# A change to a kernel

A Trainium2 kernel in Tile. Each change is traced through the code before it is run; then its result is given, and at the end why.

## The inputs

From the reference program:

~~~python
D_MODEL = 1024
BATCH = 1
SEQ = 128
DEPTH = 2
DEC_BATCH = 1
DEC_SEQ = 512
PAST_LEN = 128
GRID_W = 64
N_MIXERS = 2
N_CONV_LAYERS = (DEPTH + 1) // 2
N_SSD_LAYERS = DEPTH // 2
CONV_WIDTH = 2 * D_MODEL
CONV_K = 31
SSD_INNER = 2 * D_MODEL
SSD_HEAD_DIM = 64
SSD_HEADS = SSD_INNER // SSD_HEAD_DIM
SSD_GROUPS = 4
D_STATE = 128
SSD_CONV_K = 5
CHUNK = 128
XBC_DIM = SSD_INNER + 2 * SSD_GROUPS * D_STATE
SSD_PROJ_DIM = SSD_INNER + XBC_DIM + 2 * SSD_HEADS
EPS = 1e-6
kernel_name = 'conv_ssd_hybrid_diffusion_step'
_drawn_inputs = setup_inputs
def setup_inputs(seed: int = 0) -> dict:
    key = jax.random.key(seed)
    ks = jax.random.split(key, 32)
    f32 = jnp.float32
    nc, ns = N_CONV_LAYERS, N_SSD_LAYERS
    def nrm(k, shape, s):
        return jax.random.normal(k, shape, f32) * s
    def dt_bias(k):
        dt = jnp.exp(jax.random.uniform(k, (ns, SSD_HEADS), f32, math.log(1e-3), math.log(1e-1)))
        return dt + jnp.log(-jnp.expm1(-dt))
    state_shape = (DEC_BATCH, ns, SSD_HEADS, SSD_HEAD_DIM, D_STATE)
    return {
        'x_prompt': nrm(ks[0], (BATCH, SEQ, D_MODEL), 1.0),
        'x_sample': nrm(ks[1], (DEC_BATCH, DEC_SEQ, D_MODEL), 1.0),
        'state_fwd': nrm(ks[2], state_shape, 0.5),
        'state_bwd': nrm(ks[3], state_shape, 0.5),
        'c': nrm(ks[4], (DEC_BATCH, D_MODEL), 1.0),
        'c_ctx': nrm(ks[5], (D_MODEL,), 1.0),
        'ada_w': nrm(ks[6], (DEPTH, D_MODEL, 3 * D_MODEL), 0.5 * D_MODEL ** -0.5),
        'ada_b': nrm(ks[7], (DEPTH, 3 * D_MODEL), 0.02),
        'norm_g': 1.0 + nrm(ks[8], (DEPTH, D_MODEL), 0.1),
        'conv_w_in': nrm(ks[9], (nc, D_MODEL, 3 * CONV_WIDTH), D_MODEL ** -0.5),
        'conv_b_in': nrm(ks[10], (nc, 3 * CONV_WIDTH), 0.02),
        'conv_w_dw': nrm(ks[11], (nc, CONV_K, CONV_WIDTH), CONV_K ** -0.5),
        'conv_b_dw': nrm(ks[12], (nc, CONV_WIDTH), 0.02),
        'conv_ln_g': 1.0 + nrm(ks[13], (nc, CONV_WIDTH), 0.1),
        'conv_ln_b': nrm(ks[14], (nc, CONV_WIDTH), 0.02),
        'conv_w_out': nrm(ks[15], (nc, CONV_WIDTH, D_MODEL), CONV_WIDTH ** -0.5),
        'ssd_w_in': nrm(ks[16], (ns, D_MODEL, SSD_PROJ_DIM), D_MODEL ** -0.5),
        'ssd_w_conv': nrm(ks[17], (ns, SSD_CONV_K, XBC_DIM), SSD_CONV_K ** -0.5),
        'ssd_b_conv': nrm(ks[18], (ns, XBC_DIM), 0.02),
        'ssd_dt_bias_f': dt_bias(ks[19]),
        'ssd_dt_bias_b': dt_bias(ks[20]),
        'ssd_a_log_f': jnp.log(jax.random.uniform(ks[21], (ns, SSD_HEADS), f32, 1.0, 16.0)),
        'ssd_a_log_b': jnp.log(jax.random.uniform(ks[22], (ns, SSD_HEADS), f32, 1.0, 16.0)),
        'ssd_d': 1.0 + nrm(ks[23], (ns, SSD_HEADS), 0.1),
        'ssd_norm_g': 1.0 + nrm(ks[24], (ns, SSD_INNER), 0.1),
        'ssd_w_out': nrm(ks[25], (ns, SSD_INNER, D_MODEL), SSD_INNER ** -0.5),
        'final_norm_g': 1.0 + nrm(ks[26], (D_MODEL,), 0.1),
    }
def setup_inputs(seed=0):
    import zlib
    import numpy as np
    out = dict(_drawn_inputs(seed))
    spreads = {}
    factors = {'conv_b_in': 8.0, 'conv_b_dw': 6.715, 'conv_ln_b': 8.0, 'ssd_d': 5.682}
    for name, (base, spread) in spreads.items():
        noise = np.random.default_rng([zlib.crc32(name.encode()), seed]).standard_normal(out[name].shape)
        drawn = base * np.exp(spread * noise) if base else spread * noise
        out[name] = jnp.asarray(drawn.astype(out[name].dtype))
    for name, factor in factors.items():
        out[name] = (out[name] * factor).astype(out[name].dtype)
    return out
~~~

## The kernel

This version passes the check below. Parts that the changes do not touch are left out, as marked.

~~~python
from contextlib import ExitStack
import concourse.bass as bass
import concourse.tile as tile
from concourse import mybir
from concourse._compat import with_exitstack
F32 = mybir.dt.float32
F32R = mybir.dt.float32r
I32 = mybir.dt.int32
AF = mybir.ActivationFunctionType
ALU = mybir.AluOpType
P = 128
NT = 640
NP = 128
HN = 320
KD = 8
EPS = 1e-6
CK = 31
NH = 32
NG = 4
PW = 642
_C = {}
_n = 0
# ... lines 23 to 29 left out
NCST = _n
@with_exitstack
def trunk(ctx: ExitStack, tc: tile.TileContext, a: dict):
    nc = tc.nc
    PSUM = bass.MemoryType.PSUM
    gp = ctx.enter_context(tc.tile_pool(name="gp", bufs=1))
    dr = ctx.enter_context(tc.tile_pool(name="dr", bufs=1, space=bass.MemoryType.DRAM))
    V, S, G, T = nc.vector, nc.scalar, nc.gpsimd, nc.tensor
    cst = gp.tile([P, NCST], F32, name="cst")
    nc.sync.dma_start(out=cst, in_=a["cst"])
    def c(name, i=0, n=1):
        o = _C[name][0] + i
        return cst[:, o : o + n]
    eye = c("eye", 0, 128)
    ones = gp.tile([P, P], F32, name="ones")
    V.memset(ones, 1.0)
    epsb = gp.tile([P, 1], F32, name="epsb")
    V.memset(epsb, EPS)
    x = []
    for k in range(KD):
        t = gp.tile([P, NT], F32, name=f"x{k}")
        nc.sync.dma_start(out=t, in_=a["x"][:, k, :])
        x.append(t)
    def split_w(src, n, sub, pool=gp, bufs=(2, 3, 3)):
        wf = pool.tile([P, 1024], F32, tag="wf", bufs=bufs[0], name="wf")
        nc.sync.dma_start(out=wf[:, :n], in_=src)
        wh = pool.tile([P, 1024], F32R, tag="wh", bufs=bufs[1], name="wh")
        S.copy(out=wh[:, :n], in_=wf[:, :n])
        wl = pool.tile([P, 1024], F32R, tag="wl", bufs=bufs[2], name="wl")
        sub.tensor_sub(out=wl[:, :n], in0=wf[:, :n], in1=wh[:, :n].bitcast(F32))
        return wh, wl
    sc32 = gp.tile([P, KD, 2], F32, name="sc32")
    S.activation(out=sc32, in_=c("cond", 0, 16).rearrange("p (k c) -> p k c", c=2), func=AF.Silu)
    scr = gp.tile([P, KD, 4], F32R, name="scr")
    S.copy(out=scr[:, :, 0:2], in_=sc32)
    V.tensor_sub(out=scr[:, :, 2:4], in0=sc32, in1=scr[:, :, 0:2].bitcast(F32))
    mod = [gp.tile([P, 24, 2], F32, name=f"mod{l}") for l in range(2)]
    def ada_block(l, q, ptile, sub, **kw):
        ps = ptile("ada_ps")
        for kh in range(2):
            wh, wl = split_w(a["w_ada"][l, q, kh], 1024, sub, **kw)
            for k4 in range(4):
                k = kh * 4 + k4
                T.matmul(ps[0:4, 0:256], lhsT=scr[:, k, :], rhs=wh[:, k4 * 256 : k4 * 256 + 256], start=k == 0, stop=False)
                T.matmul(ps[0:4, 0:256], lhsT=scr[:, k, :], rhs=wl[:, k4 * 256 : k4 * 256 + 256], start=False, stop=k == 7)
        row = gp.tile([4, 256], F32, tag="ada_row", bufs=1, name="ada_row")
        V.tensor_copy(out=row, in_=ps[0:4, 0:256])
        ps2 = ptile("ada_ps2")
        for j in range(2):
            T.matmul(ps2[:, 2 * j : 2 * j + 2], lhsT=row[:, j * 128 : j * 128 + 128], rhs=c("sel", 0, 2)[0:4, :], start=True, stop=True)
        for j in range(2):
            V.tensor_scalar(out=mod[l][:, 2 * q + j, :], in0=ps2[:, 2 * j : 2 * j + 2], scalar1=c("ada_b", 24 * l + 2 * q + j), scalar2=None, op0=ALU.add)
    gsc = [gp.tile([P, KD, 2], F32, name=f"gsc{l}") for l in range(2)]
    def ada_scale(l, k):
        V.tensor_scalar(out=gsc[l][:, k, :], in0=mod[l][:, 8 + k, :], scalar1=1.0, scalar2=c(f"ng{l}", k), op0=ALU.add, op1=ALU.mult)
    def dense(ps, wh, wl, wcol, hi, lo, k, first, last):
        ws, wls = wh[:, wcol : wcol + 128], wl[:, wcol : wcol + 128]
        for n, (w, h) in enumerate(((ws, hi), (ws, lo), (wls, hi))):
            for b in range(2):
                T.matmul(ps[b][:, 0:HN], lhsT=w, rhs=h[:, b * HN : b * HN + HN], start=first and n == 0, stop=last and n == 2)
    def dense_all(ps, wh, wl, tiles, wofs):
        nk = len(tiles)
        for b in range(2):
            for k, (hi, lo) in enumerate(tiles):
                ws, wls = wh[:, wofs[k] : wofs[k] + 128], wl[:, wofs[k] : wofs[k] + 128]
                for n, (w, t) in enumerate(((ws, hi), (ws, lo), (wls, hi))):
                    T.matmul(ps[b][:, 0:HN], lhsT=w, rhs=t[:, b * HN : b * HN + HN], start=k == 0 and n == 0, stop=k == nk - 1 and n == 2)
    SEGS = ((0, 0, 0, 128), (0, 128, 1, 192), (1, 0, 1, 320))
    def rms_rstd(tiles, ptile, ttile):
        acc = ttile("rms_acc")
        S.activation(out=acc, in_=tiles[0], func=AF.Square)
        for k in range(1, KD):
            sq = ttile("rms_sq")
            S.activation(out=sq, in_=tiles[k], func=AF.Square)
            V.tensor_add(out=acc, in0=acc, in1=sq)
        rs = ttile("rms_rs")
        for b in range(2):
            ps = ptile("rms_ps")
            T.matmul(ps[:, 0:HN], lhsT=ones, rhs=acc[:, b * HN : b * HN + HN], start=True, stop=True)
            S.activation(out=rs[:, b * HN : b * HN + HN], in_=ps[:, 0:HN], func=AF.Sqrt, scale=1.0 / 1024, bias=epsb)
            V.reciprocal(out=rs[:, b * HN : b * HN + HN], in_=rs[:, b * HN : b * HN + HN])
        return rs
    def hbuf(name, dt=F32R):
        return gp.tile([P, NT], dt, tag="hT", bufs=16, name=name)
    def modulate(l, k, rs, ttile):
        t = ttile("modt")
        V.tensor_mul(out=t, in0=x[k], in1=rs)
        V.tensor_scalar(out=t[:, 0:NP], in0=t[:, 0:NP], scalar1=gsc[l][:, k, 0:1], scalar2=mod[l][:, k, 0:1], op0=ALU.mult, op1=ALU.add)
        V.tensor_scalar(out=t[:, NP:NT], in0=t[:, NP:NT], scalar1=gsc[l][:, k, 1:2], scalar2=mod[l][:, k, 1:2], op0=ALU.mult, op1=ALU.add)
        hi, lo = hbuf("h_hi"), hbuf("h_lo")
        S.copy(out=hi, in_=t)
        V.tensor_sub(out=lo, in0=t, in1=hi.bitcast(F32))
        return hi, lo
    first = {}
    h = []
    pa_ctx = ExitStack()
    pp = pa_ctx.enter_context(tc.tile_pool(name="l0ps", bufs=1, space=PSUM))
    def pada(name):
        return pp.tile([P, 512], F32, tag="ada", bufs=2, name=name)
    def mm(name):
        return [pp.tile([P, 512], F32, tag="mm", bufs=4, name=f"{name}{b}") for b in range(2)]
    with tc.tile_pool(name="sp", bufs=1) as sp:
        def stt(name):
            return sp.tile([P, NT], F32, tag="st", bufs=6, name=name)
        rs0 = rms_rstd(x, pada, stt)
        first = [(g, mm(f"u{g}_")) for g in (16, 0)]
# ... lines 136 to 147 left out
    with tc.tile_pool(name="l0", bufs=1) as lp:
        def cs(name, dt=F32):
            return lp.tile([P, NT], dt, tag="cs", bufs=32, name=name)
        vp = []
        for i in range(4):
            t = lp.tile([P, 158], F32, name=f"vp{i}")
            G.memset(t, 0.0)
            vp.append(t)
        s1 = lp.tile([P, NT], F32, name="s1")
        s2 = lp.tile([P, NT], F32, name="s2")
        def in_tile(mt):
            ps = mm(f"u{mt}_")
            wh, wl = split_w(a["w_in1"][mt], 1024, G)
            dense_all(ps, wh, wl, h, [k * 128 for k in range(KD)])
            return ps
        cv = [None] * 16
        def gate(i, psg, psa):
            sg = lp.tile([P, NT], F32, tag="tm", bufs=2, name="sg")
            for b in range(2):
                S.activation(out=sg[:, b * HN : b * HN + HN], in_=psg[b][:, 0:HN], func=AF.Sigmoid, bias=c("b_in", 16 + i))
            v = lp.tile([P, 512], F32, tag="v", bufs=3, name="v")
            vq = vp[i % 4]
            ba = c("b_in", i)
            V.scalar_tensor_tensor(out=vq[:, 15:143], in0=psa[0][:, 0:128], scalar=ba, in1=sg[:, 0:128], op0=ALU.add, op1=ALU.mult)
            V.scalar_tensor_tensor(out=v[:, 0:192], in0=psa[0][:, 128:320], scalar=ba, in1=sg[:, 128:320], op0=ALU.add, op1=ALU.mult)
            V.scalar_tensor_tensor(out=v[:, 192:512], in0=psa[1][:, 0:320], scalar=ba, in1=sg[:, 320:640], op0=ALU.add, op1=ALU.mult)
            return v, vq
        def conv(i, v, vq):
            def w(tap):
                return c("w_dw", i * CK + tap)
            acc = pp.tile([P, 512], F32, tag="cva", bufs=2, name="cva")
            S.activation(out=acc, in_=v, func=AF.Identity, scale=w(15), bias=c("b_dw", i))
            a3 = acc.rearrange("p (r w) -> p r w", w=64)
            v3 = v.rearrange("p (r w) -> p r w", w=64)
            out = cs(f"cv{i}")
            for tap in range(CK):
                d = tap - 15
                if d == 0:
                    continue
                lo, hi = max(0, -d), min(64, 64 - d)
                V.scalar_tensor_tensor(out=a3[:, :, lo:hi], in0=v3[:, :, lo + d : hi + d], scalar=w(tap), in1=a3[:, :, lo:hi], op0=ALU.mult, op1=ALU.add)
            S.copy(out=out[:, NP:NT], in_=acc)
            NB = 5
            acp = None
            for r in range(0, 30, NB):
                pr = lp.tile([P, NB, 128], F32, tag="pr", bufs=3, name="pr")
                for j in range(NB):
                    S.activation(out=pr[:, j, :], in_=vq[:, r + j : r + j + 128], func=AF.Copy, scale=w(r + j))
                if acp is None:
                    acp = pr
                else:
                    G.tensor_add(out=acp, in0=acp, in1=pr)
            last = lp.tile([P, 128], F32, tag="prl", bufs=1, name="prl")
            S.activation(out=last, in_=vq[:, 30:158], func=AF.Identity, scale=w(30), bias=c("b_dw", i))
            G.tensor_add(out=acp[:, 0:2, :], in0=acp[:, 0:2, :], in1=acp[:, 2:4, :])
            G.tensor_add(out=last, in0=last, in1=acp[:, 4, :])
            G.tensor_add(out=acp[:, 0, :], in0=acp[:, 0, :], in1=acp[:, 1, :])
            G.tensor_add(out=out[:, 0:NP], in0=last, in1=acp[:, 0, :])
            if i == 0:
                G.tensor_copy(out=s1, in_=out)
                S.activation(out=s2, in_=out, func=AF.Square)
            else:
                G.tensor_add(out=s1, in0=s1, in1=out)
                sq = lp.tile([P, NT], F32, tag="tm", bufs=2, name="sq")
                S.activation(out=sq, in_=out, func=AF.Square)
                G.tensor_add(out=s2, in0=s2, in1=sq)
            cv[i] = out
        sz = [None] * 16
        for blk in range(4):
            for i in range(4 * blk, 4 * blk + 4):
                if i == 0:
                    psg, psa = first[0][1], first[1][1]
                else:
                    psg = in_tile(16 + i)
                    psa = in_tile(i)
                conv(i, *gate(i, psg, psa))
            for i in range(4 * blk, 4 * blk + 4):
                ps = in_tile(32 + i)
                sz[i] = cs(f"sz{i}")
                for b in range(2):
                    S.activation(out=sz[i][:, b * HN : b * HN + HN], in_=ps[b][:, 0:HN], func=AF.Silu, bias=c("b_in", 32 + i))
            ada_block(0, 8 + blk, pada, G)
        for q in range(8):
            ada_block(1, q, pada, V)
        for k in range(KD):
            ada_scale(1, k)
        mu = lp.tile([P, NT], F32, tag="tm", bufs=2, name="mu")
        rl = lp.tile([P, NT], F32, tag="tm", bufs=2, name="rl")
# ... lines 236 to 261 left out
        po1 = pa_ctx.enter_context(tc.tile_pool(name="o1ps", bufs=1, space=PSUM))
        def mm(name):
            return [po1.tile([P, 512], F32, tag="mm", bufs=6, name=f"{name}{b}") for b in range(2)]
        for pi, (m0, nm) in enumerate(((0, 3), (3, 3), (6, 2))):
            pss = [mm(f"o{m0 + j}_") for j in range(nm)]
            for kp in range(8):
                wh, wl = split_w(a[f"w_out1_{pi}"][kp], 2 * nm * 128, G)
# ... lines 269 to 272 left out
            for j in range(nm):
                m = m0 + j
                for b, col, cd, n in SEGS:
                    o = b * HN + col
                    V.scalar_tensor_tensor(out=x[m][:, o : o + n], in0=pss[j][b][:, col : col + n], scalar=mod[0][:, 16 + m, cd : cd + 1], in1=x[m][:, o : o + n], op0=ALU.mult, op1=ALU.add)
    pa_ctx.close()
    with tc.tile_pool(name="l1", bufs=1) as lp, tc.tile_pool(name="l1ps", bufs=1, space=PSUM) as pp:
        def pm(name):
            return pp.tile([P, 512], F32, tag="mm", bufs=3, name=name)
        def mm(name):
            return [pm(f"{name}{b}") for b in range(2)]
        def t2k(name):
            return lp.tile([P, 656], F32, tag="t2k", bufs=3, name=name)
        def tnt(name):
            return t2k(name)[:, 0:NT]
# ... lines 288 to 292 left out
        def in_tile(name, src):
            ps = mm(name)
            wh, wl = split_w(src, 1024, V)
            dense_all(ps, wh, wl, h, [k * 128 for k in range(KD)])
            return ps
        for q in range(8, 12):
            ada_block(1, q, pm, V)
        msk = lp.tile([P, P], I32, name="msk")
        nc.sync.dma_start(out=msk, in_=a["msk"])
        R = slice(0, 64)
        cols1 = [lp.tile([P, P], F32, name=f"cols1_{ch}") for ch in range(5)]
        cols2 = [lp.tile([P, P], F32, name=f"cols2_{ch}") for ch in range(5)]
        decb = lp.tile([P, 64, 5], F32, name="decb")
        acd = dr.tile([64, NT], F32, name="acd")
        decd = dr.tile([64, 5], F32, name="decd")
        if True:
            pdt = in_tile("dt", a["w_dt"])
            def tr(name):
                if name in ("xr", "rp", "e", "q"):
                    return lp.tile([P, NT], F32, tag="yhl", bufs=4, name=name)
                return lp.tile([P, NT], F32, tag="gf", bufs=5, name=name)
            xr, rp, e, q, t, u = (tr(n) for n in ("xr", "rp", "e", "q", "t", "u"))
            xr, rp, e, q, t, u = (z[R, :] for z in (xr, rp, e, q, t, u))
            for b in range(2):
                S.activation(out=xr[:, b * HN : b * HN + HN], in_=pdt[b][R, 0:HN], func=AF.Identity, bias=c("dtb")[R, :])
            V.tensor_scalar(out=rp, in0=xr, scalar1=0.0, scalar2=None, op0=ALU.max)
            V.scalar_tensor_tensor(out=e, in0=xr, scalar=-1.0, in1=xr, op0=ALU.mult, op1=ALU.min)
            S.activation(out=e, in_=e, func=AF.Exp)
            V.tensor_scalar(out=q, in0=e, scalar1=2.0, scalar2=None, op0=ALU.add)
# ... lines 322 to 336 left out
            an = lp.tile([P, 1], F32, name="an")
# ... lines 338 to 361 left out
            de = lp.tile([P, 5], F32, name="de")
# ... lines 363 to 366 left out
            for ch in range(5):
                for stk, cols in ((stk1, cols1), (stk2, cols2)):
                    pt = pp.tile([P, 512], F32, tag="tr", bufs=1, name="pt")
# ... lines 370 to 372 left out
        for i in range(2):
            t = lp.tile([P, 646], F32, name=f"up{i}")
# ... lines 375 to 379 left out
        def xbc(name, j, tag, bufs):
            ps = in_tile(name, a["w_xbc"][j])
            u = up[nup[0] % 2]
            nup[0] += 1
            S.copy(out=u[:, 2:130], in_=ps[0][:, 0:128])
            S.copy(out=u[:, 132:324], in_=ps[0][:, 128:320])
            S.copy(out=u[:, 324:644], in_=ps[1][:, 0:320])
            acc = t2k("cacc")[:, 0:PW]
            S.activation(out=acc, in_=u[:, 0:PW], func=AF.Identity, scale=c("w_c", j * 5), bias=c("b_c", j))
            for d in range(1, 5):
                V.scalar_tensor_tensor(out=acc, in0=u[:, d : d + PW], scalar=c("w_c", j * 5 + d), in1=acc, op0=ALU.mult, op1=ALU.add)
            o = lp.tile([P, PW], F32, tag=tag, bufs=bufs, name=name)
            S.activation(out=o, in_=acc, func=AF.Silu)
            return o
        def cofs(ch):
            return 0 if ch == 0 else 2 + ch * 128
        D8 = lambda ap: ap.rearrange("p (h q) -> p h q", h=8)
        def bc64(cols, o):
            return cols[:, o : o + 8].unsqueeze(2).broadcast_to([P, 8, 64])
        grp = {}
        def phase_a(g):
            xt = [lp.tile([P, 512], F32, tag="xt", bufs=10, name=f"xt{g}_{ch}") for ch in range(5)]
            for j in range(4):
                xs = xbc("xs", 4 * g + j, "xs", 1)
                pt = pp.tile([P, 512], F32, tag="tr", bufs=1, name="ptx")
# ... lines 405 to 408 left out
                pt = pp.tile([P, 512], F32, tag="tr", bufs=1, name="ptx4")
# ... lines 410 to 412 left out
            B = xbc("B", 16 + g, "bc", 2)
            Bt = lp.tile([P, 5, 128], F32, tag="Bt", bufs=1, name="Bt")
            for c0, c1 in ((0, 4), (4, 5)):
                pt = pp.tile([P, 512], F32, tag="tr", bufs=1, name="ptb")
# ... lines 417 to 420 left out
            C = xbc("C", 20 + g, "bc", 2)
            grp[g] = (xt, B, Bt, C, None)
            yield
        def phase_z(g):
            xt, B, Bt, C, _ = grp[g]
            zs = [lp.tile([P, 512], F32, tag="zs", bufs=5, name=f"zs{g}_{ch}") for ch in range(5)]
            for hf in range(2):
                ws = [split_w(a["w_z"][2 * g + hf, kh], 1024, V) for kh in range(2)]
                for ch in range(5):
                    ps = pm("pz")
                    for k in range(KD):
                        wh, wl = ws[k // 4]
                        o = (k % 4) * 256
                        for n, (st, mv) in enumerate(((h[k][0], wh), (h[k][0], wl), (h[k][1], wh))):
                            T.matmul(ps[:, 0:256], lhsT=st[:, ch * 128 : ch * 128 + 128], rhs=mv[:, o : o + 256], start=k == 0 and n == 0, stop=k == 7 and n == 2)
                    S.activation(out=zs[ch][:, hf * 256 : hf * 256 + 256], in_=ps[:, 0:256], func=AF.Silu)
                    if ch % 2:
                        yield
                yield
            grp[g] = (xt, B, Bt, C, zs)
        def phase_b(g):
# ... lines 442 to 444 left out
            for st, key, c0 in ((sf, "st_f", 1), (sb, "st_b", 4)):
                st[c0] = lp.tile([P, 512], F32, tag="st", bufs=7, name=f"{key}{c0}")
                nc.sync.dma_start(out=st[c0], in_=a[key][g])
            def chunk_state(ch, back):
                xw = lp.tile([P, 512], F32, tag="xw", bufs=2, name="xw")
                G.tensor_mul(out=D8(xw), in0=D8(xt[ch]), in1=bc64(cols2[ch], 32 * back + o8))
                ps = pp.tile([P, 512], F32, tag="b", bufs=4, name="pst")
                T.matmul(ps, lhsT=Bt[:, ch, :], rhs=xw, start=True, stop=True)
                return ps
            def chain(step, back):
                st = sb if back else sf
                ch = 4 - step if back else 1 + step
                nx = ch - 1 if back else ch + 1
                ps = chunk_state(ch, back)
                st[nx] = lp.tile([P, 512], F32, tag="st", bufs=7, name="stn")
                dec = decb[:, 32 * back + o8 : 32 * back + o8 + 8, ch].unsqueeze(2).broadcast_to([P, 8, 64])
                G.tensor_mul(out=D8(st[nx]), in0=D8(st[ch]), in1=dec)
                V.tensor_add(out=st[nx], in0=st[nx], in1=ps)
            def final_prompt(back):
                ps = chunk_state(0, back)
                o = lp.tile([P, 512], F32, tag="st", bufs=7, name="stp")
                S.copy(out=o, in_=ps)
                nc.sync.dma_start(out=a["o_st"][back, g], in_=o)
            ssq = lp.tile([P, 5], F32, tag="ssq", bufs=2, name="ssq")
            def chunk_y(ch):
                l0 = cofs(ch)
                gfs = []
                for hq in range(2):
                    gf = lp.tile([P, 4, 128], F32, tag="gf", bufs=5, name="gf")
                    gb = lp.tile([P, 4, 128], F32, tag="gf", bufs=5, name="gb")
                    for gt, o in ((gf, o8 + 4 * hq), (gb, 32 + o8 + 4 * hq)):
                        nc.sync.dma_start(out=gt, in_=acd[o : o + 4, ch * 128 : ch * 128 + 128].unsqueeze(0).broadcast_to([P, 4, 128]))
                        G.tensor_sub(out=gt, in0=gt, in1=cols1[ch][:, o : o + 4].unsqueeze(2).broadcast_to([P, 4, 128]))
                    V.copy_predicated(out=gf, mask=msk.unsqueeze(1).broadcast_to([P, 4, 128]), data=gb)
                    S.activation(out=gf, in_=gf, func=AF.Exp)
                    gfs.append(gf)
                pcb = pp.tile([P, 512], F32, tag="b", bufs=4, name="pcb")
                T.matmul(pcb[:, 0:128], lhsT=B[:, l0 : l0 + 128], rhs=C[:, l0 : l0 + 128], start=True, stop=True)
                for gf in gfs:
                    V.tensor_mul(out=gf, in0=gf, in1=pcb[:, 0:128].unsqueeze(1).broadcast_to([P, 4, 128]))
                cbd = lp.tile([P, 1], F32, tag="cbd", bufs=2, name="cbd")
                junk = lp.tile([P, 128], F32, tag="junk", bufs=1, name="junk")
                V.scalar_tensor_tensor(out=junk, in0=pcb[:, 0:128], scalar=1.0, in1=eye, op0=ALU.mult, op1=ALU.mult, accum_out=cbd)
                co = lp.tile([P, 8], F32, tag="co", bufs=2, name="co")
                V.scalar_tensor_tensor(out=co, in0=cols2[ch][:, 96 + o8 : 104 + o8], scalar=cbd, in1=c("d", o8, 8), op0=ALU.mult, op1=ALU.add)
                y = lp.tile([P, 512], F32, tag="y", bufs=2, name="y")
                G.tensor_mul(out=D8(y), in0=D8(xt[ch]), in1=co.unsqueeze(2).broadcast_to([P, 8, 64]))
                py = pp.tile([P, 512], F32, tag="b", bufs=4, name="py")
                for hh in range(8):
                    T.matmul(py[:, hh * 64 : hh * 64 + 64], lhsT=gfs[hh // 4][:, hh % 4, :], rhs=xt[ch][:, hh * 64 : hh * 64 + 64], start=True, stop=True)
                V.tensor_add(out=y, in0=y, in1=py)
                if ch:
                    for st, o in ((sf, 64 + o8), (sb, 96 + o8)):
                        po = pp.tile([P, 512], F32, tag="b", bufs=4, name="po")
                        T.matmul(po, lhsT=C[:, l0 : l0 + 128], rhs=st[ch], start=True, stop=True)
                        yo = lp.tile([P, 512], F32, tag="yo", bufs=2, name="yo")
                        V.tensor_mul(out=D8(yo), in0=D8(po), in1=bc64(cols1[ch], o))
                        G.tensor_add(out=y, in0=y, in1=yo)
                zs = grp[g][4]
                V.tensor_mul(out=zs[ch], in0=zs[ch], in1=y)
                sq = lp.tile([P, 512], F32, tag="yo", bufs=2, name="ysq")
                S.activation(out=sq, in_=zs[ch], func=AF.Square, accum_out=ssq[:, ch : ch + 1])
            for s in range(3):
                chain(s, 0)
                chain(s, 1)
                yield
# ... lines 511 to 513 left out
            for ch in range(5):
# ... lines 515 to 522 left out
            for j in range(4):
                gj = c("sn_g", 4 * g + j)
                if g < 3:
                    hi = lp.tile([P, NT], F32R, tag="yhl", bufs=4, name="yh")
                    lo = lp.tile([P, NT], F32R, tag="yhl", bufs=4, name="yl")
                else:
                    hi, lo = hbuf("yh"), hbuf("yl")
                for c0, c1 in ((0, 4), (4, 5)):
                    pt = pp.tile([P, 512], F32, tag="tr", bufs=1, name="pty")
                    n = (c1 - c0) * 128
                    for ch in range(c0, c1):
                        T.transpose(pt[:, (ch - c0) * 128 : (ch - c0) * 128 + 128], zs[ch][:, j * 128 : j * 128 + 128], eye)
                    sl = slice(c0 * 128, c1 * 128)
                    S.activation(out=hi[:, sl], in_=pt[:, 0:n], func=AF.Copy, scale=gj)
                    V.scalar_tensor_tensor(out=lo[:, sl], in0=pt[:, 0:n], scalar=gj, in1=hi[:, sl].bitcast(F32), op0=ALU.mult, op1=ALU.subtract)
                yh.append(hi)
                yl.append(lo)
                yield
            grp[g] = (yh, yl)
        def out2(g):
            yh, yl = grp[g]
            for hf in range(2):
                tiles = [(yh[2 * hf + k], yl[2 * hf + k]) for k in range(2)]
                for mq in range(2):
                    wh, wl = split_w(a["w_out2"][g, hf, mq], 1024, V)
                    for j in range(4):
                        m = 4 * mq + j
                        ps = [pp.tile([P, 512], F32, tag="b", bufs=4, name=f"o2{b}") for b in range(2)]
                        dense_all(ps, wh, wl, tiles, [k * 512 + j * 128 for k in range(2)])
                        for b, col, cd, n in SEGS:
                            o = b * HN + col
                            V.scalar_tensor_tensor(out=x[m][:, o : o + n], in0=ps[b][:, col : col + n], scalar=mod[1][:, 16 + m, cd : cd + 1], in1=x[m][:, o : o + n], op0=ALU.mult, op1=ALU.add)
                        if j % 2:
                            yield
        def drive(main, other, most=99):
            for _ in main:
                if most:
                    next(other, None)
                    most -= 1
        def rest(*gens):
            for g in gens:
                for _ in g:
                    pass
# ... lines 566 to 579 left out
def layout(inp):
# ... lines 581 to 584 left out
    xa = np.concatenate([f["x_prompt"][0], f["x_sample"][0]], axis=0)
    z["x"] = con(xa.reshape(NT, KD, P).transpose(2, 1, 0))
    z["w_ada"] = con(f["ada_w"].reshape(2, 2, 4, P, 12, 256).transpose(0, 4, 1, 3, 2, 5)).reshape(2, 12, 2, P, 1024)
    z["w_in1"] = con(f["conv_w_in"][0].reshape(KD, P, 48, 128).transpose(2, 1, 0, 3)).reshape(48, P, 1024)
# ... lines 589 to 600 left out
    cs = np.zeros((P, NCST), np.float32)
    def put(name, arr):
        lo, hi = _C[name]
        cs[: arr.shape[0], lo:hi] = arr
    def cols(v):
        return v.reshape(-1, P).T
# ... lines 607 to 629 left out
OUTS = {"o_y": (P, KD, NT), "o_st": (2, NG, P, 512)}
def unlayout(o_y, o_st):
    import numpy as np
    y = np.ascontiguousarray(o_y.transpose(2, 1, 0)).reshape(NT, 1024)
    st = np.ascontiguousarray(o_st.reshape(2, NG, P, 8, 64).transpose(0, 1, 3, 4, 2)).reshape(2, 1, 1, NH, 64, 128)
    return (
        np.ascontiguousarray(y[:NP].reshape(1, NP, 1024)),
        np.ascontiguousarray(y[NP:].reshape(1, NT - NP, 1024)),
        st[0],
        st[1],
    )
def kernel(**inputs):
# ... lines 642 to 646 left out
    for n, v in arrays.items():
        aps[n] = nc.dram_tensor(n, v.shape, mybir.dt.from_np(v.dtype), kind="ExternalInput").ap()
    for n, s in OUTS.items():
        aps[n] = nc.dram_tensor(n, s, F32, kind="ExternalOutput").ap()
# ... lines 651 to 655 left out
~~~

## The check

Each version is built for the chip and then run in the instruction-level simulator with its race detector on. The run must end, and the outputs must be finite and agree with the reference within bounds. A version can fail by a data race, a semaphore race, a deadlock, NaN or inf, wrong values, a read of memory that it has not written, or a refusal by the build. The simulator fills memory that was never written with NaN and refuses most reads of bytes that still belong to an earlier tile. Tile gives a tile its slot at its first write; tiles of one tag take their slots in the order in which the code first writes them, while other ready work may be reordered; a deadlock over slots is found when the kernel is built.

## Change 1, to the kernel above

~~~diff
--- before.py
+++ after.py
@@ -86,15 +86,23 @@
         ws, wls = wh[:, wcol : wcol + 128], wl[:, wcol : wcol + 128]
         for n, (w, h) in enumerate(((ws, hi), (ws, lo), (wls, hi))):
             for b in range(2):
-                T.matmul(ps[b][:, 0:HN], lhsT=w, rhs=h[:, b * HN : b * HN + HN], start=first and n == 0, stop=last and n == 2)
-    def dense_all(ps, wh, wl, tiles, wofs):
+                T.matmul(ps[:, b, 0:HN], lhsT=w, rhs=h[:, b * HN : b * HN + HN], start=first and n == 0, stop=last and n == 2)
+    EVEN = ((0, HN, 0), (HN, NT, 0))
+    ODD = ((0, 384, 0), (384, NT, 128))
+    def dense_all(ps, wh, wl, tiles, wofs, banks=EVEN):
         nk = len(tiles)
-        for b in range(2):
+        for b, (t0, t1, at) in enumerate(banks):
             for k, (hi, lo) in enumerate(tiles):
                 ws, wls = wh[:, wofs[k] : wofs[k] + 128], wl[:, wofs[k] : wofs[k] + 128]
                 for n, (w, t) in enumerate(((ws, hi), (ws, lo), (wls, hi))):
-                    T.matmul(ps[b][:, 0:HN], lhsT=w, rhs=t[:, b * HN : b * HN + HN], start=k == 0 and n == 0, stop=k == nk - 1 and n == 2)
-    SEGS = ((0, 0, 0, 128), (0, 128, 1, 192), (1, 0, 1, 320))
+                    T.matmul(ps[:, b, at : at + t1 - t0], lhsT=w, rhs=t[:, t0:t1], start=k == 0 and n == 0, stop=k == nk - 1 and n == 2)
+    SEGS = ((0, slice(0, 64)), (1, slice(64, HN)))
+    def halves(t):
+        return t.rearrange("p (b n) -> p b n", b=2)
+    def gated_residual(l, m, ps):
+        for cd, sl in SEGS:
+            xv = halves(x[m])[:, :, sl]
+            V.scalar_tensor_tensor(out=xv, in0=ps[:, :, sl], scalar=mod[l][:, 16 + m, cd : cd + 1], in1=xv, op0=ALU.mult, op1=ALU.add)
     def rms_rstd(tiles, ptile, ttile):
         acc = ttile("rms_acc")
         S.activation(out=acc, in_=tiles[0], func=AF.Square)
@@ -114,20 +122,23 @@
     def modulate(l, k, rs, ttile):
         t = ttile("modt")
         V.tensor_mul(out=t, in0=x[k], in1=rs)
-        V.tensor_scalar(out=t[:, 0:NP], in0=t[:, 0:NP], scalar1=gsc[l][:, k, 0:1], scalar2=mod[l][:, k, 0:1], op0=ALU.mult, op1=ALU.add)
-        V.tensor_scalar(out=t[:, NP:NT], in0=t[:, NP:NT], scalar1=gsc[l][:, k, 1:2], scalar2=mod[l][:, k, 1:2], op0=ALU.mult, op1=ALU.add)
+        o = ttile("modo") if l else t
+        for cd, sl in SEGS:
+            tv = halves(t)[:, :, sl]
+            ov = tv if l == 0 else halves(o[:, 0:NP] if cd == 0 else o[:, NP:NT])
+            V.tensor_scalar(out=ov, in0=tv, scalar1=gsc[l][:, k, cd : cd + 1], scalar2=mod[l][:, k, cd : cd + 1], op0=ALU.mult, op1=ALU.add)
         hi, lo = hbuf("h_hi"), hbuf("h_lo")
-        S.copy(out=hi, in_=t)
-        V.tensor_sub(out=lo, in0=t, in1=hi.bitcast(F32))
+        S.copy(out=hi, in_=o)
+        V.tensor_sub(out=lo, in0=o, in1=hi.bitcast(F32))
         return hi, lo
     first = {}
     h = []
     pa_ctx = ExitStack()
     pp = pa_ctx.enter_context(tc.tile_pool(name="l0ps", bufs=1, space=PSUM))
     def pada(name):
-        return pp.tile([P, 512], F32, tag="ada", bufs=2, name=name)
+        return pp.tile([P, 512], F32, tag="ada", bufs=1, name=name)
     def mm(name):
-        return [pp.tile([P, 512], F32, tag="mm", bufs=4, name=f"{name}{b}") for b in range(2)]
+        return pp.tile([P, 2, 512], F32, tag="mm", bufs=2, name=name)
     with tc.tile_pool(name="sp", bufs=1) as sp:
         def stt(name):
             return sp.tile([P, NT], F32, tag="st", bufs=6, name=name)
@@ -148,11 +159,6 @@
     with tc.tile_pool(name="l0", bufs=1) as lp:
         def cs(name, dt=F32):
             return lp.tile([P, NT], dt, tag="cs", bufs=32, name=name)
-        vp = []
-        for i in range(4):
-            t = lp.tile([P, 158], F32, name=f"vp{i}")
-            G.memset(t, 0.0)
-            vp.append(t)
         s1 = lp.tile([P, NT], F32, name="s1")
         s2 = lp.tile([P, NT], F32, name="s2")
         def in_tile(mt):
@@ -161,48 +167,61 @@
             dense_all(ps, wh, wl, h, [k * 128 for k in range(KD)])
             return ps
         cv = [None] * 16
+        eb = []
+        for i in range(4):
+            t = lp.tile([P, 2, 30], F32, name=f"eb{i}")
+            G.memset(t, 0.0)
+            eb.append(t)
         def gate(i, psg, psa):
             sg = lp.tile([P, NT], F32, tag="tm", bufs=2, name="sg")
-            for b in range(2):
-                S.activation(out=sg[:, b * HN : b * HN + HN], in_=psg[b][:, 0:HN], func=AF.Sigmoid, bias=c("b_in", 16 + i))
-            v = lp.tile([P, 512], F32, tag="v", bufs=3, name="v")
-            vq = vp[i % 4]
-            ba = c("b_in", i)
-            V.scalar_tensor_tensor(out=vq[:, 15:143], in0=psa[0][:, 0:128], scalar=ba, in1=sg[:, 0:128], op0=ALU.add, op1=ALU.mult)
-            V.scalar_tensor_tensor(out=v[:, 0:192], in0=psa[0][:, 128:320], scalar=ba, in1=sg[:, 128:320], op0=ALU.add, op1=ALU.mult)
-            V.scalar_tensor_tensor(out=v[:, 192:512], in0=psa[1][:, 0:320], scalar=ba, in1=sg[:, 320:640], op0=ALU.add, op1=ALU.mult)
-            return v, vq
-        def conv(i, v, vq):
-            def w(tap):
-                return c("w_dw", i * CK + tap)
-            acc = pp.tile([P, 512], F32, tag="cva", bufs=2, name="cva")
-            S.activation(out=acc, in_=v, func=AF.Identity, scale=w(15), bias=c("b_dw", i))
-            a3 = acc.rearrange("p (r w) -> p r w", w=64)
-            v3 = v.rearrange("p (r w) -> p r w", w=64)
-            out = cs(f"cv{i}")
-            for tap in range(CK):
+            S.activation(out=halves(sg), in_=psg[:, :, 0:HN], func=AF.Sigmoid, bias=c("b_in", 16 + i))
+            v = lp.tile([P, NT], F32, tag="v", bufs=4, name="v")
+            V.scalar_tensor_tensor(out=halves(v), in0=psa[:, :, 0:HN], scalar=c("b_in", i), in1=halves(sg), op0=ALU.add, op1=ALU.mult)
+            return i, v
+        def w_dw(i, tap):
+            return c("w_dw", i * CK + tap)
+        def rows(t):
+            return t.rearrange("p (r w) -> p r w", w=64)
+        def conv(items, npool):
+            order = sorted((t for t in range(CK) if t != 15), key=lambda t: -abs(t - 15))
+            late, taps = order[:npool], order[npool:]
+            accp = pp.tile([P, 1536], F32, tag="cva", bufs=1, name="cva")
+            accs = [accp[:, n * NT : n * NT + NT] for n in range(len(items))]
+            for (i, v), acc in zip(items, accs):
+                S.activation(out=acc, in_=v, func=AF.Identity, scale=w_dw(i, 15), bias=c("b_dw", i))
+            for tap in taps:
                 d = tap - 15
-                if d == 0:
-                    continue
                 lo, hi = max(0, -d), min(64, 64 - d)
-                V.scalar_tensor_tensor(out=a3[:, :, lo:hi], in0=v3[:, :, lo + d : hi + d], scalar=w(tap), in1=a3[:, :, lo:hi], op0=ALU.mult, op1=ALU.add)
-            S.copy(out=out[:, NP:NT], in_=acc)
-            NB = 5
-            acp = None
-            for r in range(0, 30, NB):
-                pr = lp.tile([P, NB, 128], F32, tag="pr", bufs=3, name="pr")
-                for j in range(NB):
-                    S.activation(out=pr[:, j, :], in_=vq[:, r + j : r + j + 128], func=AF.Copy, scale=w(r + j))
-                if acp is None:
-                    acp = pr
-                else:
-                    G.tensor_add(out=acp, in0=acp, in1=pr)
-            last = lp.tile([P, 128], F32, tag="prl", bufs=1, name="prl")
-            S.activation(out=last, in_=vq[:, 30:158], func=AF.Identity, scale=w(30), bias=c("b_dw", i))
-            G.tensor_add(out=acp[:, 0:2, :], in0=acp[:, 0:2, :], in1=acp[:, 2:4, :])
-            G.tensor_add(out=last, in0=last, in1=acp[:, 4, :])
-            G.tensor_add(out=acp[:, 0, :], in0=acp[:, 0, :], in1=acp[:, 1, :])
-            G.tensor_add(out=out[:, 0:NP], in0=last, in1=acp[:, 0, :])
+                for (i, v), acc in zip(items, accs):
+                    V.scalar_tensor_tensor(out=rows(acc)[:, :, lo:hi], in0=rows(v)[:, :, lo + d : hi + d], scalar=w_dw(i, tap), in1=rows(acc)[:, :, lo:hi], op0=ALU.mult, op1=ALU.add)
+            for (i, v), acc in zip(items, accs):
+                out = cv[i]
+                e = eb[i % 4]
+                S.copy(out=e[:, 0, 14:29], in_=v[:, HN : HN + 15])
+                S.copy(out=e[:, 1, 0:15], in_=v[:, 49:64])
+                ea = e[:, :, :]
+                win = bass.AP(tensor=ea.tensor, offset=ea.offset, ap=[list(ea.ap[0]), [30, 2], [1, 15], [1, 15]])
+                wa = w_dw(i, 16)
+                wv = bass.AP(tensor=wa.tensor, offset=wa.offset, ap=[list(wa.ap[0]), [-16, 2], [1, 15], [0, 15]])
+                pr = lp.tile([P, 2, 15, 15], F32, tag="pr", bufs=1, name="seam")
+                G.tensor_tensor(out=pr, in0=win, in1=wv, op=ALU.mult)
+                for a0, a1, n in ((0, 8, 7), (0, 4, 4), (0, 2, 2), (0, 1, 1)):
+                    G.tensor_add(out=pr[:, :, a0 : a0 + n, :], in0=pr[:, :, a0 : a0 + n, :], in1=pr[:, :, a1 : a1 + n, :])
+                tps = []
+                for tap in late:
+                    d = tap - 15
+                    lo, hi = max(0, -d), min(64, 64 - d)
+                    tp = lp.tile([P, 10, 51], F32, tag="tp", bufs=3, name="tp")
+                    S.activation(out=tp[:, :, 0 : hi - lo], in_=rows(v)[:, :, lo + d : hi + d], func=AF.Copy, scale=w_dw(i, tap))
+                    tps.append((tp, lo, hi))
+                S.copy(out=out, in_=acc)
+                for tp, lo, hi in tps:
+                    G.tensor_add(out=rows(out)[:, :, lo:hi], in0=rows(out)[:, :, lo:hi], in1=tp[:, :, 0 : hi - lo])
+                oa = out[:, 49:64]
+                seam = bass.AP(tensor=oa.tensor, offset=oa.offset, ap=[list(oa.ap[0]), [HN - 49, 2], [1, 15]])
+                G.tensor_add(out=seam, in0=seam, in1=pr[:, :, 0, :])
+        def ln_sums(i):
+            out = cv[i]
             if i == 0:
                 G.tensor_copy(out=s1, in_=out)
                 S.activation(out=s2, in_=out, func=AF.Square)
@@ -211,22 +230,28 @@
                 sq = lp.tile([P, NT], F32, tag="tm", bufs=2, name="sq")
                 S.activation(out=sq, in_=out, func=AF.Square)
                 G.tensor_add(out=s2, in0=s2, in1=sq)
-            cv[i] = out
         sz = [None] * 16
-        for blk in range(4):
-            for i in range(4 * blk, 4 * blk + 4):
-                if i == 0:
-                    psg, psa = first[0][1], first[1][1]
-                else:
-                    psg = in_tile(16 + i)
-                    psa = in_tile(i)
-                conv(i, *gate(i, psg, psa))
-            for i in range(4 * blk, 4 * blk + 4):
+        def gated(i):
+            if i == 0:
+                psg, psa = first[0][1], first[1][1]
+            else:
+                psg, psa = in_tile(16 + i), in_tile(i)
+            return gate(i, psg, psa)
+        items = [gated(0), gated(1)]
+        for p in range(8):
+            nxt = [gated(2 * p + 2), gated(2 * p + 3)] if p < 7 else []
+            for i in (2 * p, 2 * p + 1):
+                cv[i] = cs(f"cv{i}")
+            conv(items, 4 if p < 7 else 0)
+            for i in (2 * p, 2 * p + 1):
                 ps = in_tile(32 + i)
                 sz[i] = cs(f"sz{i}")
-                for b in range(2):
-                    S.activation(out=sz[i][:, b * HN : b * HN + HN], in_=ps[b][:, 0:HN], func=AF.Silu, bias=c("b_in", 32 + i))
-            ada_block(0, 8 + blk, pada, G)
+                S.activation(out=halves(sz[i]), in_=ps[:, :, 0:HN], func=AF.Silu, bias=c("b_in", 32 + i))
+            for i in (2 * p, 2 * p + 1):
+                ln_sums(i)
+            if p % 2:
+                ada_block(0, 8 + p // 2, pada, G)
+            items = nxt
         for q in range(8):
             ada_block(1, q, pada, V)
         for k in range(KD):
@@ -261,7 +286,7 @@
         pa_ctx.close()
         po1 = pa_ctx.enter_context(tc.tile_pool(name="o1ps", bufs=1, space=PSUM))
         def mm(name):
-            return [po1.tile([P, 512], F32, tag="mm", bufs=6, name=f"{name}{b}") for b in range(2)]
+            return po1.tile([P, 2, 512], F32, tag="mm", bufs=4, name=name)
         for pi, (m0, nm) in enumerate(((0, 3), (3, 3), (6, 2))):
             pss = [mm(f"o{m0 + j}_") for j in range(nm)]
             for kp in range(8):
@@ -272,15 +297,13 @@
                         dense(pss[j], wh, wl, (k2 * nm + j) * 128, yh[k], yl[k], k, k == 0, k == 15)
             for j in range(nm):
                 m = m0 + j
-                for b, col, cd, n in SEGS:
-                    o = b * HN + col
-                    V.scalar_tensor_tensor(out=x[m][:, o : o + n], in0=pss[j][b][:, col : col + n], scalar=mod[0][:, 16 + m, cd : cd + 1], in1=x[m][:, o : o + n], op0=ALU.mult, op1=ALU.add)
+                gated_residual(0, m, pss[j])
     pa_ctx.close()
     with tc.tile_pool(name="l1", bufs=1) as lp, tc.tile_pool(name="l1ps", bufs=1, space=PSUM) as pp:
         def pm(name):
-            return pp.tile([P, 512], F32, tag="mm", bufs=3, name=name)
+            return pp.tile([P, 512], F32, tag="b", bufs=3, name=name)
         def mm(name):
-            return [pm(f"{name}{b}") for b in range(2)]
+            return pp.tile([P, 2, 512], F32, tag="mm", bufs=2, name=name)
         def t2k(name):
             return lp.tile([P, 656], F32, tag="t2k", bufs=3, name=name)
         def tnt(name):
@@ -293,7 +316,7 @@
         def in_tile(name, src):
             ps = mm(name)
             wh, wl = split_w(src, 1024, V)
-            dense_all(ps, wh, wl, h, [k * 128 for k in range(KD)])
+            dense_all(ps, wh, wl, h, [k * 128 for k in range(KD)], ODD)
             return ps
         for q in range(8, 12):
             ada_block(1, q, pm, V)
@@ -313,8 +336,8 @@
                 return lp.tile([P, NT], F32, tag="gf", bufs=5, name=name)
             xr, rp, e, q, t, u = (tr(n) for n in ("xr", "rp", "e", "q", "t", "u"))
             xr, rp, e, q, t, u = (z[R, :] for z in (xr, rp, e, q, t, u))
-            for b in range(2):
-                S.activation(out=xr[:, b * HN : b * HN + HN], in_=pdt[b][R, 0:HN], func=AF.Identity, bias=c("dtb")[R, :])
+            S.activation(out=xr[:, 0:NP], in_=pdt[R, 0, 0:NP], func=AF.Identity, bias=c("dtb")[R, :])
+            S.activation(out=halves(xr[:, NP:NT]), in_=pdt[R, :, 128:384], func=AF.Identity, bias=c("dtb")[R, :])
             V.tensor_scalar(out=rp, in0=xr, scalar1=0.0, scalar2=None, op0=ALU.max)
             V.scalar_tensor_tensor(out=e, in0=xr, scalar=-1.0, in1=xr, op0=ALU.mult, op1=ALU.min)
             S.activation(out=e, in_=e, func=AF.Exp)
@@ -381,9 +404,8 @@
             ps = in_tile(name, a["w_xbc"][j])
             u = up[nup[0] % 2]
             nup[0] += 1
-            S.copy(out=u[:, 2:130], in_=ps[0][:, 0:128])
-            S.copy(out=u[:, 132:324], in_=ps[0][:, 128:320])
-            S.copy(out=u[:, 324:644], in_=ps[1][:, 0:320])
+            S.copy(out=u[:, 2:130], in_=ps[:, 0, 0:NP])
+            S.copy(out=halves(u[:, 132:644]), in_=ps[:, :, 128:384])
             acc = t2k("cacc")[:, 0:PW]
             S.activation(out=acc, in_=u[:, 0:PW], func=AF.Identity, scale=c("w_c", j * 5), bias=c("b_c", j))
             for d in range(1, 5):
@@ -421,6 +443,11 @@
             C = xbc("C", 20 + g, "bc", 2)
             grp[g] = (xt, B, Bt, C, None)
             yield
+        def chunk_cols(t, ch):
+            if ch == 0:
+                return halves(t)[:, :, 0:64]
+            o = HN * ((ch - 1) // 2) + 64 + 128 * ((ch - 1) % 2)
+            return t[:, o : o + 128]
         def phase_z(g):
             xt, B, Bt, C, _ = grp[g]
             zs = [lp.tile([P, 512], F32, tag="zs", bufs=5, name=f"zs{g}_{ch}") for ch in range(5)]
@@ -448,7 +475,7 @@
             def chunk_state(ch, back):
                 xw = lp.tile([P, 512], F32, tag="xw", bufs=2, name="xw")
                 G.tensor_mul(out=D8(xw), in0=D8(xt[ch]), in1=bc64(cols2[ch], 32 * back + o8))
-                ps = pp.tile([P, 512], F32, tag="b", bufs=4, name="pst")
+                ps = pp.tile([P, 512], F32, tag="b", bufs=3, name="pst")
                 T.matmul(ps, lhsT=Bt[:, ch, :], rhs=xw, start=True, stop=True)
                 return ps
             def chain(step, back):
@@ -478,7 +505,7 @@
                     V.copy_predicated(out=gf, mask=msk.unsqueeze(1).broadcast_to([P, 4, 128]), data=gb)
                     S.activation(out=gf, in_=gf, func=AF.Exp)
                     gfs.append(gf)
-                pcb = pp.tile([P, 512], F32, tag="b", bufs=4, name="pcb")
+                pcb = pp.tile([P, 512], F32, tag="b", bufs=3, name="pcb")
                 T.matmul(pcb[:, 0:128], lhsT=B[:, l0 : l0 + 128], rhs=C[:, l0 : l0 + 128], start=True, stop=True)
                 for gf in gfs:
                     V.tensor_mul(out=gf, in0=gf, in1=pcb[:, 0:128].unsqueeze(1).broadcast_to([P, 4, 128]))
@@ -489,13 +516,13 @@
                 V.scalar_tensor_tensor(out=co, in0=cols2[ch][:, 96 + o8 : 104 + o8], scalar=cbd, in1=c("d", o8, 8), op0=ALU.mult, op1=ALU.add)
                 y = lp.tile([P, 512], F32, tag="y", bufs=2, name="y")
                 G.tensor_mul(out=D8(y), in0=D8(xt[ch]), in1=co.unsqueeze(2).broadcast_to([P, 8, 64]))
-                py = pp.tile([P, 512], F32, tag="b", bufs=4, name="py")
+                py = pp.tile([P, 512], F32, tag="b", bufs=3, name="py")
                 for hh in range(8):
                     T.matmul(py[:, hh * 64 : hh * 64 + 64], lhsT=gfs[hh // 4][:, hh % 4, :], rhs=xt[ch][:, hh * 64 : hh * 64 + 64], start=True, stop=True)
                 V.tensor_add(out=y, in0=y, in1=py)
                 if ch:
                     for st, o in ((sf, 64 + o8), (sb, 96 + o8)):
-                        po = pp.tile([P, 512], F32, tag="b", bufs=4, name="po")
+                        po = pp.tile([P, 512], F32, tag="b", bufs=3, name="po")
                         T.matmul(po, lhsT=C[:, l0 : l0 + 128], rhs=st[ch], start=True, stop=True)
                         yo = lp.tile([P, 512], F32, tag="yo", bufs=2, name="yo")
                         V.tensor_mul(out=D8(yo), in0=D8(po), in1=bc64(cols1[ch], o))
@@ -532,9 +559,13 @@
                     n = (c1 - c0) * 128
                     for ch in range(c0, c1):
                         T.transpose(pt[:, (ch - c0) * 128 : (ch - c0) * 128 + 128], zs[ch][:, j * 128 : j * 128 + 128], eye)
-                    sl = slice(c0 * 128, c1 * 128)
-                    S.activation(out=hi[:, sl], in_=pt[:, 0:n], func=AF.Copy, scale=gj)
-                    V.scalar_tensor_tensor(out=lo[:, sl], in0=pt[:, 0:n], scalar=gj, in1=hi[:, sl].bitcast(F32), op0=ALU.mult, op1=ALU.subtract)
+                    for ch in range(c0, c1):
+                        pv = pt[:, (ch - c0) * 128 : (ch - c0) * 128 + 128]
+                        ho, lw = chunk_cols(hi, ch), chunk_cols(lo, ch)
+                        if ch == 0:
+                            pv = halves(pv)
+                        S.activation(out=ho, in_=pv, func=AF.Copy, scale=gj)
+                        V.scalar_tensor_tensor(out=lw, in0=pv, scalar=gj, in1=ho.bitcast(F32), op0=ALU.mult, op1=ALU.subtract)
                 yh.append(hi)
                 yl.append(lo)
                 yield
@@ -547,11 +578,9 @@
                     wh, wl = split_w(a["w_out2"][g, hf, mq], 1024, V)
                     for j in range(4):
                         m = 4 * mq + j
-                        ps = [pp.tile([P, 512], F32, tag="b", bufs=4, name=f"o2{b}") for b in range(2)]
+                        ps = mm("o2")
                         dense_all(ps, wh, wl, tiles, [k * 512 + j * 128 for k in range(2)])
-                        for b, col, cd, n in SEGS:
-                            o = b * HN + col
-                            V.scalar_tensor_tensor(out=x[m][:, o : o + n], in0=ps[b][:, col : col + n], scalar=mod[1][:, 16 + m, cd : cd + 1], in1=x[m][:, o : o + n], op0=ALU.mult, op1=ALU.add)
+                        gated_residual(1, m, ps)
                         if j % 2:
                             yield
         def drive(main, other, most=99):
@@ -582,7 +611,7 @@
     f = {k: np.asarray(v) for k, v in inp.items()}
     con = np.ascontiguousarray
     z = {}
-    xa = np.concatenate([f["x_prompt"][0], f["x_sample"][0]], axis=0)
+    xa = np.concatenate([f["x_prompt"].reshape(2, 64, 1024), f["x_sample"].reshape(2, 256, 1024)], axis=1)
     z["x"] = con(xa.reshape(NT, KD, P).transpose(2, 1, 0))
     z["w_ada"] = con(f["ada_w"].reshape(2, 2, 4, P, 12, 256).transpose(0, 4, 1, 3, 2, 5)).reshape(2, 12, 2, P, 1024)
     z["w_in1"] = con(f["conv_w_in"][0].reshape(KD, P, 48, 128).transpose(2, 1, 0, 3)).reshape(48, P, 1024)
@@ -630,11 +659,11 @@
 OUTS = {"o_y": (P, KD, NT), "o_st": (2, NG, P, 512)}
 def unlayout(o_y, o_st):
     import numpy as np
-    y = np.ascontiguousarray(o_y.transpose(2, 1, 0)).reshape(NT, 1024)
+    y = np.ascontiguousarray(o_y.transpose(2, 1, 0)).reshape(2, HN, 1024)
     st = np.ascontiguousarray(o_st.reshape(2, NG, P, 8, 64).transpose(0, 1, 3, 4, 2)).reshape(2, 1, 1, NH, 64, 128)
     return (
-        np.ascontiguousarray(y[:NP].reshape(1, NP, 1024)),
-        np.ascontiguousarray(y[NP:].reshape(1, NT - NP, 1024)),
+        np.ascontiguousarray(y[:, :64]).reshape(1, NP, 1024),
+        np.ascontiguousarray(y[:, 64:]).reshape(1, NT - NP, 1024),
         st[0],
         st[1],
     )
~~~

### Trace

1. Hunks in order.
- `dense`, `dense_all`: the PSUM operand becomes one `[P, 2, 512]` tile; `banks=EVEN` or `ODD` picks the columns.
- `SEGS`, `halves`, `gated_residual`: new segments in a split token layout.
- `modulate`: extra tile `modo` when `l` is 1.
- `pada` bufs 2 to 1; `mm` becomes 2 slots of 2 banks.
- `vp` goes; `eb` (4 tiles `[P,2,30]`) comes; `gate`, `conv`, `ln_sums` rewritten; tags `v` 4, `cva` `[P,1536]`, `pr` 1, `tp` 3.
- The layer-0 loop runs in pairs with look-ahead.
- o1ps: `mm` bufs 4. l1ps: `mm` 2 double-bank slots, `b` 3, `pm` on tag `b`.
- Layer 1: `ODD`, `xr`, `xbc`, `chunk_cols`, `out2`.
- `layout`, `unlayout`: token order.

2. PSUM space. l0ps: `ada` 1 + `mm` 2×2 + `cva` 1536×4 = 6144 bytes, 3 banks: total 8. o1ps: 4×2 = 8. l1ps: `b` 3 + `mm` 4 + `tr` 1 = 8. The Trainium skill's PSUM page gives 8 banks per partition. All three fit exactly, provided the omitted lines open no further tag.

3. SBUF in l0. Removed: `vp` 4×640, `pr` 3×2560, `prl` 512, `v` 3×2048 = 16896 bytes. Added: `eb` 4×256, `pr` 1824, `tp` 3×2048, `v` 4×2560 = 19232. Growth is 2336. Estimated `gp`: cst about 1004 columns (names partly unseen) 4032, ones 512, epsb 32, x 20480, wf/wh/wl 32768, small ones 704, row 1024, `hT` 40960: 100512. l0: `cs` 81920, s1/s2 5120, `tm` 5120, plus 19232 = 111392. Sum 211904 against about 212,800. The margin is about 900 bytes, with lines 236 to 261 unseen. It fits on the printed lines, though narrowly.

4. Token order. `xa` is `[2,320,1024]`: half b holds prompt 64b to 64b+63, then sample 256b to 256b+255. `unlayout` reshapes to `(2, HN, 1024)` and takes `[:, :64]` and `[:, 64:]`, the inverse. In `gated_residual`, `halves(x[m])[:, :, 0:64]` gets condition 0 and `64:320` condition 1, matching the halves; `ps[:, :, sl]` uses the same split because `dense` and EVEN place tokens 0..319 and 320..639 at column 0 of the two banks.

5. `modulate`. With `l` 0, in place. With `l` 1, `ov` is `halves(o[:, 0:NP])` of shape `[P,2,64]`, and `halves(o[:, NP:NT])` of shape `[P,2,256]`, so natural order returns. All 640 columns of `o` are written before `S.copy(out=hi, in_=o)`. Does `t2k` with 3 slots suffice for `rs`, `modt`, `modo`? `rs` keeps one; `modt` for k=1 waits only for the two `tensor_scalar` of k=0, and `modo` for the `hi` and `lo` writers. No wait points forward.

6. ODD. Bank 0 columns 0..383 get tokens 0..383 and bank 1 columns 128..383 get tokens 384..639. `ps[:, :, 128:384]` therefore reads tokens 128..383 and 384..639, all written; `halves(u[:, 132:644])` puts them at the same places as before. `xr[:, NP:NT]` splits into 2×256 likewise. N=384 stays within one bank.

7. `chunk_cols` back to split order. Chunk 0 goes to `halves(t)[:, :, 0:64]`. Chunks 1..4 give o = 64, 192, 384, 512, so 512..639 closes the tile. Together with 0..63 and 320..383 every column is written exactly once. `out2` then uses EVEN, consistent with `x`.

8. Convolution rows. `rows(v)` gives 10 rows of 64: row 0 and row 5 prompt, the rest sample grid rows. Per-row taps use `lo, hi` as before, which serves the samples; the prompt lacks products crossing 63/64. Is the seam exact? For b=0, output 49+j needs w[30+m−j]·v[64+m]. `win` is e[0, s+j], with v[64+m] stored at 14+m, so s = m+14−j and the weight w[16+s] is w[30+m−j]. For b=1, output 64+j needs w[m−j]·v[49+m]; e[1, s+j] with weight w[s] gives it. The largest index is 28 of 30; unwritten places keep the `G.memset(t, 0.0)` zero. The tap step −16 moves `w_dw(i, 16)` to tap 0, inside `cst`.

9. Sum of 15 slices: (0,8,7) folds 8..14 onto 0..6, then 4, 2, 1; slice 7 is folded by the 4-step. The result sits in `pr[:, :, 0, :]`. `seam` starts at 49 with step 271: 49..63 and 320..334, the first being row 0's tail and the second row 5's head. The access patterns keep dim 0 as taken from the tile, as the Trainium skill's SBUF page demands, and the later steps stay inside the row. The bias is applied once, in the `Identity` activation.

10. Late taps. The order gives taps 0, 30, 1, 29, widths 49, 49, 50, 50, within 51. For p=7 `late` is empty and `taps` has all 30. Tag `tp` has 3 slots while four tiles are written before the first `G.tensor_add` that reads one of them in code. Does this lock? The fourth write waits for the release of the first, which needs the add, which needs `S.copy(out=out, in_=acc)`. That copy stands later in the code on ScalarE, but depends only on `acc` and a `cs` slot, not on the fourth `tp`. Ready work may be scheduled ahead of it, and no tile of tag `tp` has to be written by the copy, so the copy goes first, the add frees a slot, and the fourth write follows. No cycle over slots arises.

11. `cva`. `acc` 0 occupies floats 0..639 and `acc` 1 640..1279, so both use bank 1 (512..1023). ScalarE initialises `acc` 1 while VectorE might start on `acc` 0. Is that a collision? Both lie in one tile `accp`, and Tile serialises same-bank pairs of two engines within a tensor. The final `S.copy` pair likewise follows VectorE's last tap. Each VectorE instruction has one PSUM tensor input: `rows(v)` is SBUF. fp32 writes satisfy the 4-byte rule.

12. Look-ahead. Tag `v`: items 0,1 and 2,3 fill four slots; items 4,5 wait for `conv(0,1)`, already earlier in code. `eb[i % 4]` is reused after four items, and its readers are tracked. Tag `tm`: sg and sq are released by readers that need no later `tm` tile. `mm` with 2 slots: `first` holds both until `gate(0)`; then 17 and 1 are written and read before 18 and 2. `cs` still totals 32 for cv and sz, written in order cv0, cv1, sz0, sz1.

13. `pada` with one slot: `ada_ps` is released by the `row` copy, before `ada_ps2` is written; `rms_ps` is read by one activation. Tag `b` with three: pcb, py, po; each is drained by readers that wait on no later `b` tile in the printed lines. The `pada` and `mm` uses in lines 136 to 147 and 236 to 261 are not shown.

14. In `conv`, GpSimd work touches `e`, `cst`, `pr`, `tp`, `out`, all SBUF, per partition; PSUM is read only by S and V. `ln_sums` comes after the seam add, with reads of the whole `out`, so it is ordered behind it.

15. Weighing: no fault is established. The leading risks are the SBUF margin of about 900 bytes with unseen tiles, the hand-built patterns with step −16, and the `tp` slots. The riskiest access is `win`/`wv`, closed by the index match of step 8 and the memset of `eb`; the `tp` wait is closed by the independence of `S.copy(out=out, in_=acc)`. The forecast is a pass.

Verdict before the run: it passes the check (chance of passing: 77 in 100).

### Result

The version deadlocked.

~~~text
DeadlockException: Deadlock detected!
Tile gb_7173 (needed by I-7176, InstDMACopy from kernel.py::503) is waiting for a slot of tag 'gf' of pool 'l1' (bufs=5); all of that tag's slots are held by gf_6928, gf_6936, gf_7045, gf_7053, gf_7172.
Tile stn_6687 (needed by I-6688, InstTensorTensor from kernel.py::488) is waiting for a slot of tag 'st' of pool 'l1' (bufs=7); all of that tag's slots are held by st_b4_6567, st_f1_6565, stn_6574, stn_6581, stn_6640, stn_6647, stn_6680.
Tile pz_6768 (needed by I-6769, InstMatmult from kernel.py::462) is waiting for a slot of tag 'b' of pool 'l1ps' (bufs=3); all of that tag's slots are held by pst_6685, pst_6756, pst_6763.
Tile xw_8026 (needed by I-8027, InstTensorTensor from kernel.py::477) is waiting for a slot of tag 'xw' (without tag= or offset=, a tile's tag is its name) of pool 'l1' (bufs=2); all of that tag's slots are held by xw_7960, xw_7967.
Tile B_7412 (needed by I-7413, InstActivation from kernel.py::414) is waiting for a slot of tag 'bc' of pool 'l1' (bufs=2); all of that tag's slots are held by B_6419, C_6494.
Tile wh_7690 (needed by I-7691, InstTensorCopy from kernel.py::57) is waiting for a slot of tag 'wh' (without tag= or offset=, a tile's tag is its name) of pool 'gp' (bufs=3); all of that tag's slots are held by wh_6692, wh_6698, wh_7624.
Tile wf_7820 (needed by I-7821, InstDMACopy from kernel.py::55) is waiting for a slot of tag 'wf' (without tag= or offset=, a tile's tag is its name) of pool 'gp' (bufs=2); all of that tag's slots are held by wf_7688, wf_7754.
If the tiles on a line above must be live at the same time, raise bufs= for their tag or give some of them another tag.
  line 680, in kernel: with tile.TileContext(nc) as tc:
~~~

## Trying a fix

The message shows `pst_6685`, `pst_6756` and `pst_6763` holding all three slots of `b`, so `pz_6768` cannot be written. `pst_6685` is read by the add into `stn_6687`, the eighth chain state, while seven hold tag `st`. The other two are likely the `final_prompt` results, called on left-out lines; their `stp` tiles queue in `st` behind `stn_6687`. A state is freed when `chunk_y(1)` multiplies by `sf[1]`, but `zs`, `pcb`, `py` and `po` all need `b` first. With four slots, and `pm` on tag `mm`, one remained; the change cut `b` to three and moved `pm` there. PSUM's eight banks are full, so a fourth slot is unavailable. The repair lets the prompt results drain without `st`: `yo` has the same shape, two slots, and costs no space.

~~~diff
--- before.py
+++ after.py
@@ -490,5 +490,5 @@
             def final_prompt(back):
                 ps = chunk_state(0, back)
-                o = lp.tile([P, 512], F32, tag="st", bufs=7, name="stp")
+                o = lp.tile([P, 512], F32, tag="yo", bufs=2, name="stp")
                 S.copy(out=o, in_=ps)
                 nc.sync.dma_start(out=a["o_st"][back, g], in_=o)
~~~

Both `stp` tiles now wait only for earlier users of `yo` and leave by DMA. Only `pst_6685` stays blocked, so two `b` slots serve `pz`, `pcb`, `py` and `po` until `sf[1]` is released and `stn_6687` is written. SBUF and PSUM totals do not move. The remaining risk is the left-out driver order, which might place the next group's `pz` before this group's last `b` tiles, and numerical faults not yet run. A pass is likely. Chance of passing: 82 in 100.

The patched version passed the check.

The run confirms that the build ends and the outputs agree; it was not run on a chip. The patch cures the fault for the check: two of the three stuck `pst` tiles now drain through `yo`. It adds no slot and gives up only some room on `yo`, shared with `yo` and `ysq`. Eight states against seven `st` slots remain, so `pst_6685` still depends on a later `chunk_y(1)`. The calls of `final_prompt` and `chunk_y` stand on left-out lines, so their order was inferred. That `pst_6756` and `pst_6763` are the prompt results is borne out by the run, since the patch alters only `final_prompt`.

## Why change 1 failed

Deciding rule, from the description of the check: tiles of one tag are first written, and so take their slots, in code order, and a deadlock over slots is found when the kernel is built.

The kernel before the change had the same eight states against `bufs=7`. What protected it was the fourth slot of `b`, which carried `pcb`, `py` and `po` in turn, while `pz` used `mm`.

On a chip. The build stops while the instructions are being ordered, so no program exists and nothing reaches a chip.

The trace in hindsight. Step 13 went wrong: "Tag `b` with three: pcb, py, po; each is drained by readers that wait on no later `b` tile in the printed lines." It left out `pst` and `pz`, both on tag `b`, and asked only about later `b` tiles, not about tiles of another tag. The drain of `pst` needs an `st` slot, or in the patched version, for the prompt results, a `yo` slot.

The count was printed: two initial states plus `chain(s, 0)` and `chain(s, 1)` for three steps make eight, against `bufs=7`. Following the read that frees the first of them would have led back to tag `b`.

Step 15's "no fault is established" inherits this. The narrow SBUF sum of step 3 and the `tp` wait of step 10 do not appear in the message, and the patched version passed with both as they were.

To carry over. When a change lowers `bufs` of a tag or moves another tile onto it, list every tile of that tag and, for each, which slot of another tag its reader needs. If that other tag is itself oversubscribed, count how many tiles can be stuck at once and check that a slot remains for the tiles that must be written before, or by, the instruction whose read frees it.
